# A change to a kernel

A Trainium2 kernel in raw Bass for eight cores. Each change is traced through the code before it is run; then its result is given, and at the end why.

## The inputs

From the reference program:

~~~python
D_MODEL = 1024
BATCH = 8
SEQ = 4096
DEPTH = 2
N_MIXERS = 2
N_A = (DEPTH + 1) // 2
N_B = DEPTH // 2
D_FF = 2816
LRU_WIDTH = D_MODEL
LRU_HEADS = 4
LRU_BLOCK = LRU_WIDTH // LRU_HEADS
CONV_WIDTH = 4
LRU_C = 8.0
HEAD_DIM = 64
N_Q_HEADS = D_MODEL // HEAD_DIM
N_KV_HEADS = 2
Q_PER_KV = N_Q_HEADS // N_KV_HEADS
WINDOW = 128
ATTN_BLOCK = WINDOW
QKV_WIDTH = (N_Q_HEADS + 2 * N_KV_HEADS) * HEAD_DIM
RMS_EPS = 1e-6
NEG_INF = -1e30
kernel_name = "hybrid_rglru_swa_sink_macaron"
def setup_inputs(seed: int = 0) -> dict:
    key = jax.random.key(seed)
    ks = iter(jax.random.split(key, 40))
    f32 = jnp.float32
    def nrm(shape, fan_in):
        return jax.random.normal(next(ks), shape, f32) * (fan_in ** -0.5)
    def gain(shape):
        return 1.0 + 0.05 * jax.random.normal(next(ks), shape, f32)
    def bias(shape):
        return 0.01 * jax.random.normal(next(ks), shape, f32)
    x = jax.random.normal(next(ks), (BATCH, SEQ, D_MODEL), f32)
    norm_ffn = gain((DEPTH, 2, 2, D_MODEL))
    norm_mix = gain((DEPTH, 2, D_MODEL))
    ffn_w_gate = nrm((DEPTH, 2, D_MODEL, D_FF), D_MODEL)
    ffn_w_up = nrm((DEPTH, 2, D_MODEL, D_FF), D_MODEL)
    ffn_w_down = nrm((DEPTH, 2, D_FF, D_MODEL), D_FF)
    lru_w_in = nrm((N_A, D_MODEL, 2 * LRU_WIDTH), D_MODEL)
    lru_b_in = bias((N_A, 2 * LRU_WIDTH))
    lru_conv_w = nrm((N_A, CONV_WIDTH, LRU_WIDTH), CONV_WIDTH)
    lru_conv_b = bias((N_A, LRU_WIDTH))
    lru_w_a = nrm((N_A, LRU_HEADS, LRU_BLOCK, LRU_BLOCK), LRU_BLOCK)
    lru_b_a = bias((N_A, LRU_WIDTH))
    lru_w_i = nrm((N_A, LRU_HEADS, LRU_BLOCK, LRU_BLOCK), LRU_BLOCK)
    lru_b_i = bias((N_A, LRU_WIDTH))
    a0 = jax.random.uniform(next(ks), (N_A, LRU_WIDTH), f32, 0.81, 0.998)
    base = a0 ** (1.0 / LRU_C)
    lru_lambda = jnp.log(base) - jnp.log1p(-base)
    lru_w_out = nrm((N_A, LRU_WIDTH, D_MODEL), LRU_WIDTH)
    lru_b_out = bias((N_A, D_MODEL))
    attn_w_qkv = nrm((N_B, D_MODEL, QKV_WIDTH), D_MODEL)
    attn_b_qkv = bias((N_B, QKV_WIDTH))
    attn_sinks = jax.random.normal(next(ks), (N_B, N_Q_HEADS), f32)
    attn_w_o = nrm((N_B, N_Q_HEADS * HEAD_DIM, D_MODEL), N_Q_HEADS * HEAD_DIM)
    attn_b_o = bias((N_B, D_MODEL))
    return {"x": x, "norm_ffn": norm_ffn, "norm_mix": norm_mix,
            "ffn_w_gate": ffn_w_gate, "ffn_w_up": ffn_w_up, "ffn_w_down": ffn_w_down,
            "lru_w_in": lru_w_in, "lru_b_in": lru_b_in, "lru_conv_w": lru_conv_w,
            "lru_conv_b": lru_conv_b, "lru_w_a": lru_w_a, "lru_b_a": lru_b_a,
            "lru_w_i": lru_w_i, "lru_b_i": lru_b_i, "lru_lambda": lru_lambda,
            "lru_w_out": lru_w_out, "lru_b_out": lru_b_out,
            "attn_w_qkv": attn_w_qkv, "attn_b_qkv": attn_b_qkv, "attn_sinks": attn_sinks,
            "attn_w_o": attn_w_o, "attn_b_o": attn_b_o}
~~~

## The kernel

This version passes the check below. Parts that the changes do not touch are left out, as marked.

~~~python
import numpy as np
from contextlib import ExitStack
import concourse.bass as bass
import concourse.mybir as mybir
from concourse.bass_utils import run_bass_kernel_spmd
F32 = mybir.dt.float32
BF16 = mybir.dt.bfloat16
I32 = mybir.dt.int32
AF = mybir.ActivationFunctionType
ALU = mybir.AluOpType
AX = mybir.AxisListType
D = 1024
SEQ = 4096
DFF = 2816
NCH = 8
NFF = 22
# ... lines 17 to 22 stand in the diff
NCORES = 8
NS = 2
NWS = 8
WCOLS = 2048
OFFSET = 100.0
WINDOW_OPS = 16
QUANT = 16
RANK_PE = (0, 1)
RANK_EV = (1, 0)
SILU = "tanh"
# ... lines 33 to 39 stand in the diff
WM_LIN, WM_LG, WM_LOUT, WM_AQ, WM_AKV, WM_AO = 0, 8, 12, 16, 20, 21
STAGES = ("ffn0", "lru", "ffn1", "ffn2", "attn", "ffn3")
HOP = 0.13
DMA_PIECE = 1.6
DMA_LAND = 2.4
MM_TAIL = 0.17
TABLE = 1.28
SERVES = dict(ln=(6,), exp=(0, 6), tanh=(0, 18, 11, 2), silu=(18,), gelu=(11,), sig=(2,), sqrt=(3,))
class Sem:
    def __init__(self, nc, es, name):
        self.h = es.enter_context(nc.semaphore(name))
        self.v = 0
class Res:
    __slots__ = ("lw", "rd")
    def __init__(self):
# ... lines 55 to 73 stand in the diff
        o.cls = NS * self.seg[o.s] + o.s
        o.kind = self.kind
        o.preds, o.succs, o.prio, o.end, o.done = set(), [], 0.0, 0.0, False
        for k in o.reads:
            st = self.res.setdefault(k, [None, []])
            if st[0] is not None:
                o.preds.add(st[0])
        for k in o.writes:
            st = self.res.setdefault(k, [None, []])
            if st[0] is not None:
                o.preds.add(st[0])
            o.preds.update(st[1])
        for k in o.writes:
            self.res[k] = [o.i, []]
        for k in o.reads:
            if k not in o.writes:
                self.res[k][1].append(o.i)
        o.preds.discard(o.i)
        if piece is not None:
            self.users[piece] += 1
        self.ops.append(o)
        return o
# ... lines 96 to 99 left out
def schedule(rec, offset, nws, window):
# ... lines 101 to 122 left out
    tab = None
    order = []
    total = len(ops)
    while len(order) < total:
        best = None
        for e in engines:
            fe = free[e]
            for s in range(NS):
# ... lines 131 to 134 left out
                while p < n and seen < window:
# ... lines 136 to 143 left out
                    pc = o.piece
# ... lines 145 to 161 left out
        _, o, st = best
        pc = o.piece
        if pc is not None and pc not in slot_of:
# ... lines 165 to 191 left out
    return order, ring, slot_of, max(o.end for o in ops)
class Emitter:
    def __init__(self, nc, es):
        self.nc = nc
        self.eng = dict(pe=nc.tensor, act=nc.scalar, dve=nc.vector, pool=nc.gpsimd, sp=nc.sync)
        self.esem = {k: Sem(nc, es, "s_" + k) for k in self.eng}
# ... lines 198 to 204 left out
    def wait(self, en, sem, val):
        w = self.waited[en]
        if w.get(sem, 0) >= val:
            return
        self.eng[en].wait_ge(sem.h, val)
        w[sem] = val
    def put(self, en, fn, reads, writes, dsem=None):
        need = {}
        for k in reads:
            r = self.R(k)
            if r.lw is not None and need.get(r.lw[0], 0) < r.lw[1]:
                need[r.lw[0]] = r.lw[1]
        for k in writes:
            r = self.R(k)
            if r.lw is not None and need.get(r.lw[0], 0) < r.lw[1]:
                need[r.lw[0]] = r.lw[1]
            for s, v in r.rd.items():
                if need.get(s, 0) < v:
                    need[s] = v
        for s, v in need.items():
            self.wait(en, s, v)
        ins = fn(self.eng[en])
        if dsem is not None:
            dsem.v += 16
            ins.then_inc(dsem.h, 16)
            tok = (dsem, dsem.v)
        else:
            sem = self.esem[en]
            sem.v += 1
            ins.then_inc(sem.h, 1)
            tok = (sem, sem.v)
        for k in writes:
            r = self.R(k)
            r.lw = tok
            r.rd = {}
        for k in reads:
            r = self.R(k)
            if r.rd.get(tok[0], 0) < tok[1]:
                r.rd[tok[0]] = tok[1]
def act_t(n, psum=True, ptr=0):
    return (0.168 if psum else 0.203) + 0.093 * ptr + n / 1200.0
def build_program(stages=STAGES, ntiles=NT, offset=OFFSET):
# ... lines 247 to 259 left out
    with ExitStack() as es:
        def sb(name, shape, dt):
            return es.enter_context(nc.sbuf_tensor(name, shape, dt))
        X = [sb(f"X{s}", [128, NCH, T], F32) for s in range(NS)]
        XN = [sb(f"XN{s}", [128, NCH, T], BF16) for s in range(NS)]
        BIG = [sb(f"BIG{s}", [128, 5632], F32) for s in range(NS)]
        HY = [sb(f"HY{s}", [128, NCH, T], BF16) for s in range(NS)]
        FB = [sb(f"FB{s}", [128, NCH, T], F32) for s in range(NS)]
        SQ = [sb(f"SQ{s}", [128, NCH, T], BF16) for s in range(NS)]
        SG = [sb(f"SG{s}", [128, 2, T], F32 if SILU != "silu" else BF16) for s in range(NS)]
        NR = [sb(f"NR{s}", [128, 3, 128], F32) for s in range(NS)]
        SEL = sb("SEL", [128, 4], BF16 if SPLIT else F32)
# ... lines 272 to 297 stand in the diff
        QUARTC = sb("QUARTC", [128, 1], F32)
        PSALL = es.enter_context(nc.psum_tensor("psall", [128, 8 * 512], F32))
        PS = [PSALL[:, i * 512:(i + 1) * 512] for i in range(8)]
        E = Emitter(nc, es)
        wsem = [Sem(nc, es, f"w{i}") for i in range(NWS)]
        hsem = [Sem(nc, es, f"h{i}") for i in range(NWS)]
        isem = [[Sem(nc, es, f"xi{s}_{i}") for i in range(NCH)] for s in range(NS)]
        ssem = [Sem(nc, es, f"st{i}") for i in range(NWS)]
        xsem = [[Sem(nc, es, f"xl{s}_{i}") for i in range(NCH)] for s in range(NS)]
        osem = [[Sem(nc, es, f"xo{s}_{i}") for i in range(NCH)] for s in range(NS)]
        asem = [[Sem(nc, es, f"xa{s}_{i}") for i in range(NCH)] for s in range(NS)]
        csem = [Sem(nc, es, f"cst{i}") for i in range(2)]
        E.put("sp", lambda e: e.dma_start(out=PV[:, :], in_=pvec[:, :]), [], ["PV"], dsem=csem[0])
        E.put("sp", lambda e: e.dma_start(out=BC[:, :], in_=bcast[:, :]), [], ["BC"], dsem=csem[1])
        for en in ("act", "dve", "pool"):
            for c in csem:
                E.wait(en, c, c.v)
        E.put("dve", lambda e: e.memset(ONES[:, :], 1.0), [], ["ONES"])
# ... lines 316 to 332 stand in the diff
              ["CL"], ["CL"])
        E.put("dve", lambda e: e.tensor_scalar(out=CL[:, 8:16], in0=CL[:, 0:8], scalar1=-8.0, scalar2=None,
                                               op0=ALU.mult), ["CL"], ["CL"])
        E.put("dve", lambda e: e.tensor_scalar(out=CL[:, 16:24], in0=CL[:, 0:8], scalar1=-16.0, scalar2=None,
                                               op0=ALU.mult), ["CL"], ["CL"])
        E.put("dve", lambda e: e.tensor_scalar(out=CL[:, 24:32], in0=PV[:, BA:BA + 8], scalar1=0.5, scalar2=None,
                                               op0=ALU.mult), ["PV"], ["CL"])
        E.put("dve", lambda e: e.tensor_scalar(out=CL[:, 32:40], in0=PV[:, BI:BI + 8], scalar1=0.5, scalar2=None,
                                               op0=ALU.mult), ["PV"], ["CL"])
        E.put("dve", lambda e: e.tensor_scalar(out=CL[:, 40:48], in0=CL[:, 0:8], scalar1=-4.0, scalar2=None,
                                               op0=ALU.mult), ["CL"], ["CL"])
        E.put("dve", lambda e: e.memset(MHALF[:, :], -0.5), [], ["MHALF"])
        E.put("dve", lambda e: e.memset(QUARTC[:, :], 0.25), [], ["QUARTC"])
# ... lines 346 to 360 stand in the diff
                op=ALU.add), ["IDENT"], ["ROWS"])
        rt = 1.0
        if SPLIT:
            E.put("dve", lambda e: e.tensor_reduce(
                out=KEYS, in_=IDENT[:, :].rearrange("p (g r) -> p g r", r=32)[:, :, 0:3], axis=AX.X, op=ALU.add),
                ["IDENT"], [("BIG", 0, 0)])
            E.put("dve", lambda e: e.tensor_scalar(out=SEL[:, :], in0=KEYS, scalar1=rt, scalar2=None, op0=ALU.mult),
                  [("BIG", 0, 0)], ["SEL"])
            E.put("dve", lambda e: e.memset(KEEP[:, 0:1], -1), [], ["KEEP"])
            E.put("dve", lambda e: e.memset(KEEP[:, 1:2], -256), [], ["KEEP"])
            for j, (hi, lo) in ((0, (-65536, 0)), (1, (-256, -65536))):
                for c, v in ((0, hi), (1, lo)):
                    E.put("dve", lambda e, c=c, v=v: e.memset(ROWI[:, 0:1], v), [], [("BIG", 0, 1)])
                    E.put("dve", lambda e, j=j, c=c: e.copy_predicated(
                        KEEP[:, c:c + 1], ROWS[:, j:j + 1].bitcast(I32), ROWI[:, 0:1]),
                        ["ROWS", ("BIG", 0, 1)], ["KEEP"])
# ... lines 377 to 380 left out
        for en in ("act", "pe", "pool"):
            E.wait(en, E.esem["dve"], E.esem["dve"].v)
        E.wait("pe", E.esem["pool"], E.esem["pool"].v)
        rec = Recorder()
        slot_of = {}
        bank_i = [0] * NS
        def nb(s):
            b = 4 * s + bank_i[s] % 4
            bank_i[s] += 1
            return b
        def nb2(s):
            if bank_i[s] % 2:
                bank_i[s] += 1
            b = 4 * s + bank_i[s] % 4
            bank_i[s] += 2
            return b
        def wv(p, lo, hi):
            return W[:, slot_of[p], lo:hi]
        def piece_src(key):
# ... lines 400 to 406 left out
            base = dict(lin=WM_LIN, lg=WM_LG, lout=WM_LOUT, aq=WM_AQ, akv=WM_AKV, ao=WM_AO)[kind]
            r = base + (key[2] if len(key) > 2 else 0)
            return wmix[r], bmix[r], (1024 if kind == "lg" else 2048), ("m", r)
        def mm(out_ap, pairs, reads, writes, piece=None, start=True, stop=True):
            n = len(pairs)
            cost = sum(f / 2400.0 + 0.0025 for _, _, f in pairs)
            def fn(e):
                ins = None
                for i, (l, r, _) in enumerate(pairs):
                    la = wv(*l) if isinstance(l, tuple) else l
                    ra = wv(*r) if isinstance(r, tuple) else r
                    ins = nc.tensor.matmul(out_ap, lhsT=la, rhs=ra, start=(start and i == 0),
                                           stop=(stop and i == n - 1))
                return ins
            rec.add("pe", fn, reads, writes, occ=cost, lat=cost + MM_TAIL, piece=piece)
        def act(out, in_, func, reads, writes, n=T, psum=True, ptr=0, tab=None, **kw):
            t = act_t(n, psum, ptr)
            rec.add("act", lambda e: e.activation(out=out, in_=in_, func=func, **kw), reads, writes,
                    occ=t - 0.095, lat=t, tab=tab)
        def dve(fn, reads, writes, t):
            rec.add("dve", fn, reads, writes, occ=max(t - 0.09, 0.06), lat=t)
        def dma(en, sem, out, in_, reads, writes, accum=False, lat=4.0):
            if accum:
                rec.add(en, lambda e: e.dma_start(out=out, in_=in_, accum_op=ALU.add), reads, writes, occ=1.5, lat=lat,
                        dsem=sem)
            else:
                rec.add(en, lambda e: e.dma_start(out=out, in_=in_), reads, writes, occ=0.1, lat=lat, dsem=sem)
        def rows(name, s, n=NCH):
            return [(name, s, c) for c in range(n)]
        def bigu(s, lo, hi):
            return [("BIG", s, u) for u in range(lo // 256, (hi - 1) // 256 + 1)]
        def rstd(s, src, name, eps):
            b1 = nb(s)
            def fn(e):
                ins = None
                for kc in range(NCH):
                    for g in range(4):
                        ins = nc.tensor.matmul(PS[b1][32 * g:32 * g + 32, 0:128], lhsT=ONES[:, 0:32],
                                               rhs=src[:, kc, g * 128:(g + 1) * 128], start=(kc == 0), stop=(kc == 7),
                                               tile_position=(0, 32 * g))
                return ins
            rec.add("pe", fn, rows(name, s) + ["ONES"], [("PS", b1)], occ=0.65, lat=0.65 + MM_TAIL)
            V, Y, Z = (NR[s][:, i, :] for i in range(3))
            rV, rY, rZ = (("NR", s, i) for i in range(3))
# ... lines 451 to 471 left out
            if SPLIT:
                Yi, Zi, Vi = Y.bitcast(I32), Z.bitcast(I32), V.bitcast(I32)
                dve(lambda e: e.tensor_scalar(out=Zi, in0=Yi, scalar1=KEEP[:, 0:1], scalar2=None,
                                              op0=ALU.bitwise_and), [rY], [rZ], 0.24)
                dve(lambda e: e.tensor_scalar(out=Vi, in0=Yi, scalar1=KEEP[:, 1:2], scalar2=None,
                                              op0=ALU.bitwise_and), [rY], [rV], 0.24)
                YB = Y.bitcast(BF16)[:, 0:128]
                dve(lambda e: e.tensor_tensor(out=YB, in0=Z, in1=V, op=ALU.subtract), [rZ, rV], [rY], sm)
            b2 = nb(s)
            def bc(e):
                ins = None
                for g in range(4):
                    ins = nc.tensor.matmul(PS[b2][:, g * 128:(g + 1) * 128],
                                           lhsT=SEL[:, g:g + 1].broadcast_to([128, 128]),
                                           rhs=(YB if SPLIT else Y), start=True, stop=True)
                return ins
            rec.add("pe", bc, [rY, "SEL"], [("PS", b2)], occ=0.33 if SPLIT else 1.05,
# ... lines 489 to 494 stand in the diff
        def norm_in(s, gcol):
            if not sq_ready[s]:
                for kc in range(NCH):
                    act(SQ[s][:, kc, :], X[s][:, kc, :], AF.Square, [("X", s, kc)], [("SQ", s, kc)], psum=False)
            sq_ready[s] = False
            b = norm_stats(s)
            for kc in range(NCH):
                dve(lambda e, kc=kc: e.scalar_tensor_tensor(
                    out=XN[s][:, kc, :], in0=X[s][:, kc, :], scalar=PV[:, gcol + kc:gcol + kc + 1],
                    in1=PS[b], op0=ALU.mult, op1=ALU.mult),
                    [("X", s, kc), ("PS", b)], [("XN", s, kc)], 0.742)
        def norm_out(s, gt, gcol, presq, final=None, eps=EPS):
            b = norm_stats(s, eps)
            for i in range(NCH):
                if final is not None:
# ... lines 510 to 512 left out
                    dma("pool", asem[s][i], outT3[:, i, final * T:(final + 1) * T], FB[s][:, i, :],
# ... lines 514 to 524 left out
        def early_io(s, k):
            for i in range(NCH):
                dma("pool" if HW else "sp", osem[s][i], outT3[:, i, k * T:(k + 1) * T], X[s][:, i, :], [("X", s, i)], [("OUT", s, i)],
                    lat=16.0)
            if k + NS < ntiles:
                for i in range(NCH):
                    dma("pool" if HW else "sp", xsem[s][i], X[s][:, i, :], xT3[:, i, (k + NS) * T:(k + NS + 1) * T], [], [("X", s, i)],
                        lat=16.0)
# ... lines 533 to 551 left out
        def out_proj(s, k, kind, bcol, gt, gcol, presq, final=None):
            for ip in range(4):
                p = rec.new_piece((kind, k, ip))
                for i2 in range(2):
# ... lines 556 to 558 left out
                    act(FB[s][:, i, :], PS[bf], AF.Identity, [("PS", bf)], [("FB", s, i)], ptr=1,
                        bias=PV[:, bcol + i:bcol + i + 1], scale=1.0)
# ... lines 561 to 628 left out
        def lru(s, k, presq, final=None):
# ... lines 630 to 640 left out
            def inproj(hd):
                Yv, PREv, rY, rPRE = Ys[hd % 2], PREs[hd % 2], rYs[hd % 2], rPREs[hd % 2]
                for cc in range(2):
# ... lines 644 to 649 left out
                    act(Yv[:, cc, :], PS[by], AF.Gelu_apprx_tanh, [("PS", by)], rY[cc], ptr=1, tab="gelu",
                        bias=PV[:, BIN + c:BIN + c + 1], scale=1.0)
                    act(PREv[:, cc, 3:3 + T], PS[bp], AF.Identity, [("PS", bp)], rPRE, ptr=1,
                        bias=PV[:, BIN + 8 + c:BIN + 8 + c + 1], scale=1.0)
            inproj(0)
            for hd in range(4):
# ... lines 656 to 658 left out
                for cc in range(2):
# ... lines 660 to 662 left out
                    act(XBv[:, cc, :], PREv[:, cc, 3:3 + T], AF.Identity, rPRE, rXBs[cc], psum=False, ptr=2,
                        scale=PV[:, CW + 3 * 8 + c:CW + 3 * 8 + c + 1], bias=PV[:, CB + c:CB + c + 1])
# ... lines 665 to 678 left out
                for oc in range(2):
# ... lines 680 to 686 left out
                    act(FB[s][:, oc, :], PS[br], AF.Tanh, [("PS", br)], [("FB", s, oc)], ptr=1, tab="tanh",
                        bias=CL[:, 24 + c:24 + c + 1], scale=0.5)
                    act(FB[s][:, 4 + oc, :], PS[bi], AF.Tanh, [("PS", bi)], [("FB", s, 4 + oc)], ptr=1, tab="tanh",
                        bias=CL[:, 32 + c:32 + c + 1], scale=0.5)
# ... lines 691 to 697 left out
                for oc in range(2):
                    act(Mm[oc], Rr[oc], AF.Exp, rR[oc], rM[oc], psum=False, ptr=2, tab="exp",
                        scale=CL[:, 8 + cs[oc]:8 + cs[oc] + 1], bias=CL[:, 8 + cs[oc]:8 + cs[oc] + 1])
                    act(Rr[oc], Rr[oc], AF.Exp, rR[oc], rR[oc], psum=False, ptr=2, tab="exp",
                        scale=CL[:, 40 + cs[oc]:40 + cs[oc] + 1], bias=CL[:, 40 + cs[oc]:40 + cs[oc] + 1])
                for oc in range(2):
                    act(Mm[oc], Mm[oc], AF.Sqrt, rM[oc], rM[oc], psum=False, ptr=1, tab="sqrt",
                        bias=QUARTC[:, 0:1], scale=-0.25)
                for oc in range(2):
                    dve(lambda e, oc=oc, Ii=Ii: e.scalar_tensor_tensor(
                        out=Ii[oc], in0=Ii[oc], scalar=1.0, in1=XBv[:, oc, :], op0=ALU.add, op1=ALU.mult),
                        rI[oc] + rXBs[oc], rI[oc], 0.745)
                    dve(lambda e, oc=oc, Ii=Ii, Mm=Mm: e.tensor_tensor(out=Ii[oc], in0=Ii[oc], in1=Mm[oc], op=ALU.mult),
                        rI[oc] + rM[oc], rI[oc], 0.692)
                for oc in range(2):
                    dve(lambda e, oc=oc, Ii=Ii, Mm=Mm, Rr=Rr, cs=cs: e.tensor_tensor_scan(
                        out=Mm[oc], data0=Rr[oc], data1=Ii[oc], initial=HST[:, cs[oc]:cs[oc] + 1],
                        op0=ALU.mult, op1=ALU.add), rR[oc] + rI[oc] + [("HST", cs[oc])], rM[oc], 1.268)
                    dve(lambda e, oc=oc, Mm=Mm, cs=cs: e.tensor_copy(out=HST[:, cs[oc]:cs[oc] + 1],
                                                                     in_=Mm[oc][:, T - 1:T]),
                        rM[oc], [("HST", cs[oc])], 0.141)
                for oc in range(2):
                    dve(lambda e, oc=oc, Mm=Mm, cs=cs, Yv=Yv: e.tensor_tensor(out=HY[s][:, cs[oc], :], in0=Mm[oc],
# ... lines 721 to 858 stand in the diff
                if 0 <= i - 1 < NSTEP:
# ... lines 860 to 866 stand in the diff
            rec.cur = s
            for i in range(NCH):
                dma("sp", isem[s][i], X[s][:, i, :], xT3[:, i, s * T:(s + 1) * T],
                    [("X", s - 1, NCH - 1)] if s else [], [("X", s, i)], lat=12.0)
        for k in range(ntiles):
            s = rec.cur = k % NS
            sq_ready[s] = False
# ... lines 874 to 879 stand in the diff
                elif st == "lru":
                    lru(s, k, presq, final)
                elif st == "attn":
                    attn(s, k, presq, final)
                if not st.startswith("ffn"):
                    rec.seg[s] += 1
        order, ring, slots, span = schedule(rec, offset, NWS, WINDOW_OPS)
        slot_of.update(slots)
        left = list(rec.users)
        state = dict(issued=0)
        kept = set()
        pending = []
        def store(upto):
            while pending and pending[0][0] <= upto:
                i, scr, ncols, name = pending.pop(0)
                slot = i % NWS
                E.put("sp", lambda e: e.dma_start(out=scr[:, 0:ncols], in_=W[:, slot, 0:ncols]),
                      [("W", slot)], [("SCR",) + name], dsem=ssem[slot])
        def issue():
            while state["issued"] < len(ring):
                i = state["issued"]
                if i == FIRST_W:
                    E.wait("pool", isem[0][NCH - 1], 16)
# ... lines 903 to 906 left out
                if HW and name in kept:
                    E.put("sp", lambda e: e.dma_start(out=W[:, slot, 0:ncols], in_=scr[:, 0:ncols]),
                          [("SCR",) + name], [("W", slot)], dsem=hsem[slot])
                else:
                    E.put("pool", lambda e: e.dma_start(out=W[:, slot, 0:ncols], in_=src[:, 0:ncols]),
                          [], [("W", slot)], dsem=wsem[slot])
# ... lines 913 to 917 left out
        for o in order:
            if o.en == "sp":
                E.put(o.en, o.fn, o.reads, o.writes, dsem=o.dsem)
        issue()
        for o in order:
            if o.en == "sp":
                continue
            rd = list(o.reads)
            if o.piece is not None:
                rd.append(("W", slot_of[o.piece]))
            E.put(o.en, o.fn, rd, o.writes, dsem=o.dsem)
            if o.piece is not None:
                left[o.piece] -= 1
                if left[o.piece] == 0:
                    issue()
        store(len(ring))
        for i in range(NWS):
            E.wait("sp", ssem[i], ssem[i].v)
        for s in range(NS):
# ... lines 937 to 942 stand in the diff
    return w.reshape(k // 128, 128, n).transpose(1, 0, 2)
def _cols(v):
    return np.ascontiguousarray(v.reshape(-1, 128).T)
def prepare_shared(inp):
    f = np.float32
    g = {k: np.asarray(v, dtype=f) for k, v in inp.items() if k != "x"}
    wgu = np.empty((4, NFF, 128, 2048), f)
    wdn = np.empty((4, 16, 128, 1408), f)
    for l in range(2):
        for w in range(2):
# ... lines 953 to 1021 left out
~~~

## The check

Each version is built for the chip and then run in the instruction-level simulator with its race detector on. The run must end, and the outputs must be finite and agree with the reference within bounds. A version can fail by a data race, a semaphore race, a deadlock, NaN or inf, wrong values, a read of memory that it has not written, or a refusal by the build. The simulator fills memory that was never written with NaN and refuses most reads of bytes that still belong to an earlier tile. The race detector takes semaphore waits and drains, with what follows from them, as order. Queue order serves between TensorE's matmuls and transposes, except in the row-tile case below; on another engine it does not order a compute instruction's write after an earlier compute instruction's read, whatever the distance. It also counts as data races, when nothing orders them, two engines on one PSUM bank and 32-partition quadrant, reads included; two matmuls from different row tiles of one tiling mode into one bank and quadrant; and two Pool instructions in which different Q7 cores both read or both write the same 16 partitions, the cores being counted from each operand's start partition. A wait on an engine's compute instruction covers its earlier compute instructions. Most reads of SBUF or PSUM bytes last written under another tensor's name are refused, padding included.

## Change 1, to the kernel above

~~~diff
--- before.py
+++ after.py
@@ -17,6 +17,7 @@
 T = 512
 NT = SEQ // T
 EPS = 1e-6
+SCALE = 0.125
 RS_MAGIC = float(0x5F1FFFF9)
 RS_A = 2.38924456
 RS_C = 0.5 * 0.703952253
@@ -33,7 +34,6 @@
 HW = True
 ROOT = "newton"
 SPLIT = True
-ATT2 = False
 STORE_LAG = 4
 FIRST_W = 2
 NF, NM, BIN, CW, CB, BA, BI, LAM, BO, BQ, BK, AO, NPV = 0, 64, 96, 112, 144, 152, 160, 168, 176, 184, 192, 200, 208
@@ -55,19 +55,21 @@
         self.lw = None
         self.rd = {}
 class Op:
-    __slots__ = ("i", "s", "en", "fn", "reads", "writes", "occ", "lat", "tab", "piece", "dsem", "preds", "nsucc",
+    __slots__ = ("tag", "i", "s", "en", "fn", "reads", "writes", "occ", "lat", "tab", "piece", "dsem", "preds", "nsucc",
                  "prio", "cls", "kind", "end", "done", "succs")
 class Recorder:
     def __init__(self):
         self.ops = []
         self.res = {}
         self.cur = 0
+        self.tag = ""
         self.users = []
         self.seg = [0] * NS
         self.kind = 0
         self.pkeys = []
     def add(self, en, fn, reads=(), writes=(), occ=0.6, lat=None, tab=None, piece=None, dsem=None):
         o = Op()
+        o.tag = self.tag
         o.i, o.s, o.en, o.fn = len(self.ops), self.cur, en, fn
         o.reads, o.writes = tuple(reads), tuple(writes)
         o.occ, o.lat, o.tab, o.piece, o.dsem = occ, (occ if lat is None else lat), tab, piece, dsem
@@ -272,26 +274,24 @@
         MHALF = sb("MHALF", [128, 1], F32)
         KEEP = sb("KEEP", [128, 2], I32)
         ROWS = sb("ROWS", [128, 4], F32)
-        ST = [sb(f"ST{s}", [128, 3, 16], F32) for s in range(NS)]
+        ST = [sb(f"ST{s}", [128, 4, 16], F32) for s in range(NS)]
         W = sb("W", [128, NWS, WCOLS], BF16)
         PV = sb("PV", [128, NPV], F32)
         BC = sb("BC", [128, 144], F32)
         CG = sb("CG", [128, 64], F32)
-        CL = sb("CL", [128, 48], F32)
-        NSINK = sb("NSINK", [128, 16], F32)
-        NSMAX = sb("NSMAX", [128, 1], F32)
+        CL = sb("CL", [128, 56], F32)
         ONES = sb("ONES", [128, 128], BF16)
         IDENT = sb("IDENT", [128, 128], BF16)
-        MASK = sb("MASK", [128, 256], BF16)
-        MASK0 = sb("MASK0", [128, 256], BF16)
-        MTMP = BIG[0][:, 0:256]
+        MC = sb("MC", [128, 128], BF16)
+        MP = sb("MP", [128, 128], BF16)
+        LE = sb("LE", [128, 128], F32)
         KEYS = BIG[0][:, 0:4]
         ROWI = BIG[0][:, 256:260].bitcast(I32)
         RT = [HY[s][:, 0:2, :].rearrange("p c t -> p (c t)").bitcast(F32) for s in range(NS)]
         HST = sb("HST", [128, 8], F32)
         CARRY = sb("CARRY", [128, 8, 4], F32)
-        KC = sb("KC", [128, 128], BF16)
-        VC = sb("VC", [128, 2, 128], BF16)
+        KC = sb("KC", [128, 256], BF16)
+        VC = sb("VC", [128, 128], BF16)
         EPSC = sb("EPSC", [128, 1], F32)
         EPSC4 = sb("EPSC4", [128, 1], F32)
         ONEC = sb("ONEC", [128, 1], F32)
@@ -316,17 +316,12 @@
         E.put("dve", lambda e: e.memset(HST[:, :], 0.0), [], [("HST", c) for c in range(8)])
         E.put("dve", lambda e: e.memset(CARRY[:, :, :], 0.0), [], [("CARRY", c) for c in range(8)])
         E.put("dve", lambda e: e.memset(KC[:, :], 0.0), [], ["KC"])
-        E.put("dve", lambda e: e.memset(VC[:, :, :], 0.0), [], ["VC"])
-        E.put("dve", lambda e: e.memset(MTMP, 0.0), [], [("BIG", 0, 0)])
+        E.put("dve", lambda e: e.memset(VC[:, :], 0.0), [], ["VC"])
         E.put("dve", lambda e: e.memset(EPSC[:, :], EPS), [], ["EPSC"])
         E.put("dve", lambda e: e.memset(EPSC4[:, :], 4.0 * EPS), [], ["EPSC4"])
         E.put("dve", lambda e: e.memset(ONEC[:, :], 1.0), [], ["ONEC"])
         E.put("dve", lambda e: e.tensor_scalar(out=CG[:, :], in0=PV[:, NF:NF + 64], scalar1=0.5, scalar2=None,
                                                op0=ALU.mult), ["PV"], ["CG"])
-        E.put("dve", lambda e: e.tensor_scalar(out=NSINK[:, :], in0=BC[:, 128:144], scalar1=-1.0, scalar2=None,
-                                               op0=ALU.mult), ["BC"], ["NSINK"])
-        E.put("dve", lambda e: e.tensor_reduce(out=NSMAX[:, :], in_=NSINK[:, :], axis=AX.X, op=ALU.min),
-              ["NSINK"], ["NSMAX"])
         E.put("act", lambda e: e.activation(out=CL[:, 0:8], in_=PV[:, LAM:LAM + 8], func=AF.Exp, scale=-1.0),
               ["PV"], ["CL"])
         E.put("act", lambda e: e.activation(out=CL[:, 0:8], in_=CL[:, 0:8], func=AF.Ln, bias=1.0, scale=1.0),
@@ -346,15 +341,19 @@
         E.put("pool", lambda e: e.affine_select(out=IDENT[:, :], in_=ONES[:, :], pattern=[[-1, 128]],
                                                 compare_op=ALU.is_equal, fill=0.0, base=0, channel_multiplier=1),
               ["ONES"], ["IDENT"])
-        E.put("pool", lambda e: e.affine_select(out=MTMP, in_=MTMP, pattern=[[1, 256]],
-                                                compare_op=ALU.is_ge, fill=-30000.0, base=-1, channel_multiplier=-1),
-              [("BIG", 0, 0)], [("BIG", 0, 0)])
-        E.put("pool", lambda e: e.affine_select(out=MASK[:, :], in_=MTMP, pattern=[[-1, 256]],
-                                                compare_op=ALU.is_ge, fill=-30000.0, base=128, channel_multiplier=1),
-              [("BIG", 0, 0)], ["MASK"])
-        E.put("pool", lambda e: e.affine_select(out=MASK0[:, :], in_=MASK[:, :], pattern=[[1, 256]],
-                                                compare_op=ALU.is_ge, fill=-30000.0, base=-128, channel_multiplier=0),
-              ["MASK"], ["MASK0"])
+        E.put("pool", lambda e: e.affine_select(out=MC[:, :], in_=ONES[:, :], pattern=[[1, 128]],
+                                                compare_op=ALU.is_ge, fill=0.0, base=0, channel_multiplier=-1),
+              ["ONES"], ["MC"])
+        E.put("pool", lambda e: e.affine_select(out=MP[:, :], in_=ONES[:, :], pattern=[[-1, 128]],
+                                                compare_op=ALU.is_ge, fill=0.0, base=-1, channel_multiplier=1),
+              ["ONES"], ["MP"])
+        E.put("dve", lambda e: e.memset(LE[:, :], 1.0), [], ["LE"])
+        E.put("pool", lambda e: e.affine_select(out=LE[:, :], in_=LE[:, :], pattern=[[-1, 128]],
+                                                compare_op=ALU.is_ge, fill=0.0, base=0, channel_multiplier=1),
+              ["LE"], ["LE"])
+        E.put("dve", lambda e: e.tensor_scalar(out=CL[:, 48:56], in0=PV[:, BQ:BQ + 8], scalar1=SCALE, scalar2=None,
+                                               op0=ALU.mult), ["PV"], ["CL"])
+        E.wait("dve", E.esem["pool"], E.esem["pool"].v)
         for j in range(3):
             E.put("dve", lambda e, j=j: e.tensor_reduce(
                 out=ROWS[:, j:j + 1], in_=IDENT[:, :].rearrange("p (g r) -> p g r", r=32)[:, :, j], axis=AX.X,
@@ -489,6 +488,7 @@
                     lat=(0.33 if SPLIT else 1.05) + MM_TAIL)
             return b2
         def norm_stats(s, eps=EPS):
+            rec.tag = rec.tag.split("/")[0] + "/n"
             return rstd(s, SQ[s], "SQ", eps)
         sq_ready = [False] * NS
         xn_ready = [False] * NS
@@ -721,138 +721,138 @@
                                                                               in1=Yv[:, oc, :], op=ALU.mult),
                         rM[oc] + rY[oc], [("HY", s, cs[oc])], 0.682)
             out_proj(s, k, "lout", BO, PV, NM + 8, presq, final)
-        SCALE = 0.125
         NB_ = T // 128
+        NEE = 4
+        NPT = 4
         def attn(s, k, presq, final=None):
             BIGb = BIG[s][:, :].bitcast(BF16)
-            QZ = BIGb[:, 0:8192].rearrange("p (c h t) -> p c h t", c=8, h=2)
-            KT = BIGb[:, 8192:8192 + 128 + T]
-            VP = BIGb[:, 8832:8832 + (NB_ + 1) * 256].rearrange("p (b h m) -> p b h m", b=NB_ + 1, h=2)
-            rQ = [bigu(s, c * 512, (c + 1) * 512) for c in range(8)]
-            rQZ = bigu(s, 0, 4096)
-            rKT = bigu(s, 4096, 4416)
-            rVP = bigu(s, 4416, 4416 + (NB_ + 1) * 128)
-            EEs = [FB[s][:, kk, :].bitcast(BF16).rearrange("p (h q) -> p h q", h=4) for kk in range(3)]
-            PTs = [FB[s][:, 3 + kk, :].bitcast(BF16).rearrange("p (a q) -> p a q", a=8) for kk in range(3)]
-            rEE = [("FB", s, kk) for kk in range(3)]
-            rPT = [("FB", s, 3 + kk) for kk in range(3)]
+            Q = BIGb[:, 0:4096].rearrange("p (c t) -> p c t", c=8)
+            KZ = BIGb[:, 4096:4096 + 2 * (128 + T)].rearrange("p (h t) -> p h t", h=2)
+            V = BIGb[:, 5632:5632 + (NB_ + 1) * 128].rearrange("p (b m) -> p b m", b=NB_ + 1)
+            EEs = [BIGb[:, 6656 + 1024 * i:6656 + 1024 * i + 520].rearrange("p (h q) -> p h q", h=4)
+                   for i in range(NEE)]
+            PTs = [FB[s][:, 2 * i:2 * i + 2, :].bitcast(BF16).rearrange("p w (g a q) -> p w g a q", g=2, a=4)
+                   for i in range(NPT)]
+            rQ = [bigu(s, c * 256, (c + 1) * 256) for c in range(8)]
+            rKZ = bigu(s, 2048, 2688)
+            rV = bigu(s, 2816, 3136)
+            rEE = [bigu(s, 3328 + 512 * i, 3840 + 512 * i) for i in range(NEE)]
             norm_in(s, NM + 16)
             if final is not None:
                 early_io(s, final)
-            dve(lambda e: e.memset(QZ[64:128, :, 0, :], 0.0), [], rQZ, 3.47)
-            dve(lambda e: e.memset(QZ[0:64, :, 1, :], 0.0), [], rQZ, 3.47)
-            dve(lambda e: e.memset(VP[:, 1:NB_ + 1, 0, 64:128], 0.0), [], rVP, 0.27)
-            dve(lambda e: e.memset(VP[:, 1:NB_ + 1, 1, 0:64], 0.0), [], rVP, 0.27)
-            dve(lambda e: e.tensor_copy(out=KT[:, 0:128], in_=KC[:, :]), ["KC"], rKT, 0.19)
-            dve(lambda e: e.tensor_copy(out=VP[:, 0, :, :], in_=VC[:, :, :]), ["VC"], rVP, 0.22)
+            dve(lambda e: e.memset(KZ[64:128, 0, :], 0.0), [], rKZ, 0.6)
+            dve(lambda e: e.memset(KZ[0:64, 1, :], 0.0), [], rKZ, 0.6)
+            dve(lambda e: e.tensor_copy(out=KZ[:, :, 0:128], in_=KC[:, :].rearrange("p (h t) -> p h t", h=2)), ["KC"],
+                rKZ, 0.25)
+            dve(lambda e: e.tensor_copy(out=V[:, 0, :], in_=VC[:, :]), ["VC"], rV, 0.19)
             p = rec.new_piece(("akv", k))
             b = nb(s)
             mm_x(s, b, p, 0)
-            act(KT[:, 128:128 + T], PS[b], AF.Identity, [("PS", b)], rKT, ptr=1, bias=PV[:, BK:BK + 1], scale=1.0)
+            act(KZ[0:64, 0, 128:128 + T], PS[b][0:64, :], AF.Identity, [("PS", b)], rKZ, ptr=1, bias=PV[0:64, BK:BK + 1],
+                scale=1.0)
+            act(KZ[64:128, 1, 128:128 + T], PS[b][64:128, :], AF.Identity, [("PS", b)], rKZ, ptr=1,
+                bias=PV[64:128, BK:BK + 1], scale=1.0)
             b = nb(s)
             for blk in range(NB_):
                 mm(PS[b][:, blk * 128:(blk + 1) * 128],
                    [(XN[s][:, kc, blk * 128:(blk + 1) * 128], (p, 1024 + kc * 128, 1024 + (kc + 1) * 128), 128)
                     for kc in range(NCH)], rows("XN", s), [("PS", b)], piece=p)
-            PSv = PS[b].rearrange("p (b m) -> p b m", b=NB_)
             dve(lambda e: e.tensor_tensor(
-                out=VP[:, 1:NB_ + 1, 0, 0:64], in0=PSv[:, :, 0:64],
-                in1=BC[:, 0:64].unsqueeze(1).broadcast_to([128, NB_, 64]), op=ALU.add), [("PS", b)], rVP, 0.424)
-            dve(lambda e: e.tensor_tensor(
-                out=VP[:, 1:NB_ + 1, 1, 64:128], in0=PSv[:, :, 64:128],
-                in1=BC[:, 64:128].unsqueeze(1).broadcast_to([128, NB_, 64]), op=ALU.add), [("PS", b)], rVP, 0.425)
-            dve(lambda e: e.tensor_copy(out=KC[:, :], in_=KT[:, T:T + 128]), rKT, ["KC"], 0.196)
-            dve(lambda e: e.tensor_copy(out=VC[:, :, :], in_=VP[:, NB_, :, :]), rVP, ["VC"], 0.22)
+                out=V[:, 1:NB_ + 1, :], in0=PS[b].rearrange("p (b m) -> p b m", b=NB_),
+                in1=BC[:, 0:128].unsqueeze(1).broadcast_to([128, NB_, 128]), op=ALU.add), [("PS", b)], rV, 0.686)
+            dve(lambda e: e.tensor_copy(out=KC[:, :].rearrange("p (h t) -> p h t", h=2), in_=KZ[:, :, T:T + 128]), rKZ,
+                ["KC"], 0.25)
+            dve(lambda e: e.tensor_copy(out=VC[:, :], in_=V[:, NB_, :]), rV, ["VC"], 0.19)
             for pq in range(4):
                 p = rec.new_piece(("aq", k, pq))
                 for c2 in range(2):
                     c = 2 * pq + c2
                     b = nb(s)
                     mm_x(s, b, p, c2 * 1024)
-                    act(QZ[0:64, c, 0, :], PS[b][0:64, :], AF.Identity, [("PS", b)], rQ[c], ptr=1,
-                        bias=PV[0:64, BQ + c:BQ + c + 1], scale=1.0)
-                    act(QZ[64:128, c, 1, :], PS[b][64:128, :], AF.Identity, [("PS", b)], rQ[c], ptr=1,
-                        bias=PV[64:128, BQ + c:BQ + c + 1], scale=1.0)
+                    act(Q[:, c, :], PS[b], AF.Identity, [("PS", b)], rQ[c], ptr=1, bias=CL[:, 48 + c:49 + c],
+                        scale=SCALE)
             steps = [(n, g) for n in range(NB_) for g in range(4)]
             NSTEP = len(steps)
             def phaseA(i):
                 n, g = steps[i]
-                kk = i % 3
-                b = nb2(s)
-                mk = MASK0 if (k == 0 and n == 0) else MASK
+                kk = i % NEE
                 for hp in range(2):
                     c = 2 * g + hp
-                    for hf in range(2):
-                        mm(PSALL[:, (b + hp) * 512 + hf * 256:(b + hp) * 512 + (hf + 1) * 256],
-                           [(QZ[:, c, hf, n * 128:(n + 1) * 128], KT[:, n * 128:n * 128 + 256], 256),
-                            (IDENT[:, :], mk[:, :], 256)],
-                           rQ[c] + rKT + ["IDENT"], [("PS", b + hp)])
-                for hp in range(2):
-                    bank = b + hp
-                    mxc = 0 if hp == 0 else 14
-                    ngc = 1 if hp == 0 else 15
-                    dve(lambda e, bank=bank, mxc=mxc: e.tensor_reduce(
-                        out=ST[s][:, kk, mxc:mxc + 1], in_=PS[bank], axis=AX.X, op=ALU.max),
-                        [("PS", bank)], [("ST", s, kk, 0, hp)], 0.685)
-                    dve(lambda e, mxc=mxc, ngc=ngc: e.tensor_scalar(
-                        out=ST[s][:, kk, ngc:ngc + 1], in0=ST[s][:, kk, mxc:mxc + 1], scalar1=-SCALE,
-                        scalar2=NSMAX[:, 0:1], op0=ALU.mult, op1=ALU.min),
-                        [("ST", s, kk, 0, hp)], [("ST", s, kk, 1, hp)], 0.214)
+                    b = nb(s)
+                    S4 = PS[b].rearrange("p (h w j) -> p h w j", h=2, w=2)
+                    S2 = PS[b].rearrange("p (h r) -> p h r", h=2)
+                    mm(PS[b], [(Q[:, c, n * 128:(n + 1) * 128], KZ[:, :, n * 128:n * 128 + 256], 512)], rQ[c] + rKZ,
+                       [("PS", b)])
+                    if k == 0 and n == 0:
+                        dve(lambda e, S4=S4: e.memset(S4[:, :, 0, :], -30000.0), [], [("PS", b)], 0.42)
+                    dve(lambda e, S4=S4: e.copy_predicated(
+                        S4[:, :, 0, :], LE[:, :].bitcast(I32).unsqueeze(1).broadcast_to([128, 2, 128]), S4[:, :, 1, :]),
+                        [("PS", b)], [("PS", b)], 0.45)
+                    dve(lambda e, S4=S4, c=c: e.tensor_copy(out=S4[:, :, 1, 0], in_=BC[:, 128 + 2 * c:130 + 2 * c]),
+                        [("PS", b)], [("PS", b)], 0.15)
+                    dve(lambda e, S2=S2, hp=hp: e.tensor_reduce(
+                        out=ST[s][:, kk, hp:hp + 1], in_=S2[:, :, 0:129], axis=AX.XY, op=ALU.max, negate=True),
+                        [("PS", b)], [("ST", s, kk, 0, hp)], 0.42)
                     for hf in range(2):
                         hh = 2 * hp + hf
-                        rec.add("act", lambda e, bank=bank, hf=hf, hh=hh, ngc=ngc: e.activation(
-                            out=EEs[kk][:, hh, :], in_=PSALL[:, bank * 512 + hf * 256:bank * 512 + (hf + 1) * 256],
-                            func=AF.Exp, bias=ST[s][:, kk, ngc:ngc + 1], scale=SCALE,
+                        rec.add("act", lambda e, S2=S2, hf=hf, hh=hh, hp=hp: e.activation(
+                            out=EEs[kk][:, hh, 0:129], in_=S2[:, hf, 0:129],
+                            func=AF.Exp, bias=ST[s][:, kk, hp:hp + 1], scale=1.0,
                             accum_out=ST[s][:, kk, 2 + hh:3 + hh]),
-                            [("PS", bank), ("ST", s, kk, 1, hp)],
-                            [("EE", s, kk, hh), ("ST", s, kk, 2, hh)] + ([rEE[kk]] if hh == 0 else []),
-                            occ=0.60, lat=0.67, tab="exp")
-                    rec.add("act", lambda e, hp=hp, ngc=ngc: e.activation(
-                        out=ST[s][:, kk, 6 + 2 * hp:8 + 2 * hp],
-                        in_=BC[:, 128 + 4 * g + 2 * hp:128 + 4 * g + 2 * hp + 2],
-                        func=AF.Exp, bias=ST[s][:, kk, ngc:ngc + 1], scale=1.0),
-                        [("ST", s, kk, 1, hp)], [("ST", s, kk, 3, hp)], occ=0.2, lat=0.296, tab="exp")
+                            [("PS", b), ("ST", s, kk, 0, hp)],
+                            [("EE", s, kk, hh), ("ST", s, kk, 2, hh)] + (rEE[kk] if hh == 0 else []),
+                            occ=0.48, lat=0.57, tab="exp")
             def phaseB(i):
-                n, g = steps[i]
-                kk = i % 3
-                dve(lambda e: e.tensor_tensor(out=ST[s][:, kk, 10:14], in0=ST[s][:, kk, 2:6],
-                                              in1=ST[s][:, kk, 6:10], op=ALU.add),
-                    [("ST", s, kk, 2, hh) for hh in range(4)] + [("ST", s, kk, 3, hp) for hp in range(2)],
-                    [("ST", s, kk, 4)], 0.154)
-                dve(lambda e: e.reciprocal(out=ST[s][:, kk, 10:14], in_=ST[s][:, kk, 10:14]),
-                    [("ST", s, kk, 4)], [("ST", s, kk, 4)], 0.178)
+                kk = i % NEE
+                dve(lambda e: e.reciprocal(out=ST[s][:, kk, 10:14], in_=ST[s][:, kk, 2:6]),
+                    [("ST", s, kk, 2, hh) for hh in range(4)], [("ST", s, kk, 4)], 0.178)
                 for hh in range(4):
                     dve(lambda e, hh=hh: e.tensor_scalar(
-                        out=EEs[kk][:, hh, :], in0=EEs[kk][:, hh, :], scalar1=ST[s][:, kk, 10 + hh:11 + hh],
+                        out=EEs[kk][:, hh, 0:128], in0=EEs[kk][:, hh, 0:128], scalar1=ST[s][:, kk, 10 + hh:11 + hh],
                         scalar2=None, op0=ALU.mult),
-                        [("EE", s, kk, hh), ("ST", s, kk, 4)], [("EE", s, kk, hh)], 0.283)
+                        [("EE", s, kk, hh), ("ST", s, kk, 4)], [("EE", s, kk, hh)], 0.22)
             def phaseB2(i):
-                kk = i % 3
+                kk = i % NEE
                 bt = nb(s)
-                PTb = PS[bt].bitcast(BF16)
+                PTb = PS[bt].bitcast(BF16)[:, 0:512]
+                P3 = PTb.rearrange("p (a q) -> p a q", a=4)
+                j = (i // 2) % NPT
+                pp, pc = PTs[j][:, 0, i % 2, :, :], PTs[j][:, 1, i % 2, :, :]
+                rp, rc = ("PT", s, j, 0, i % 2), ("PT", s, j, 1, i % 2)
+                fbp = [("FB", s, 2 * j)] if i % 2 == 0 else []
+                fbc = [("FB", s, 2 * j + 1)] if i % 2 == 0 else []
                 def emit_tr(e):
                     ins = None
                     for hh in range(4):
-                        for k2 in range(2):
-                            a_ = hh * 2 + k2
-                            ins = nc.tensor.transpose(PTb[:, a_ * 128:(a_ + 1) * 128],
-                                                      EEs[kk][:, hh, k2 * 128:(k2 + 1) * 128], IDENT[:, :])
+                        ins = nc.tensor.transpose(PTb[:, hh * 128:(hh + 1) * 128], EEs[kk][:, hh, 0:128], IDENT[:, :])
                     return ins
-                rec.add("pe", emit_tr, [rEE[kk], "IDENT"] + [("EE", s, kk, hh) for hh in range(4)], [("PS", bt)],
-                        occ=8 * 0.058, lat=8 * 0.058 + MM_TAIL)
-                act(PTs[kk], PTb.rearrange("p (a q) -> p a q", a=8), AF.Copy, [("PS", bt)], [rPT[kk]], n=1024)
+                rec.add("pe", emit_tr, rEE[kk] + ["IDENT"] + [("EE", s, kk, hh) for hh in range(4)], [("PS", bt)],
+                        occ=4 * 0.058, lat=4 * 0.058 + MM_TAIL)
+                dve(lambda e: e.tensor_tensor(out=pc, in0=P3, in1=MC[:, :].unsqueeze(1).broadcast_to([128, 4, 128]),
+                                              op=ALU.mult), [("PS", bt)], [rc] + fbc, 0.686)
+                act(pp, P3, AF.Copy, [("PS", bt)], [rp] + fbp, n=512)
+                rec.add("pool", lambda e: e.tensor_tensor(
+                    out=pp, in0=pp, in1=MP[:, :].unsqueeze(1).broadcast_to([128, 4, 128]), op=ALU.mult), [rp], [rp],
+                    occ=1.2, lat=1.3)
             def phaseC(i):
                 n, g = steps[i]
-                kk = i % 3
+                j = (i // 2) % NPT
+                pt = PTs[j].rearrange("p w g (c f) q -> p w (g c) f q", f=2)
                 bo = nb(s)
-                for ci in range(2):
-                    mm(PS[bo][:, ci * 128:(ci + 1) * 128],
-                       [(VP[:, n + k2, hf, :], PTs[kk][:, (ci * 2 + hf) * 2 + k2, :], 128)
-                        for hf in range(2) for k2 in range(2)],
-                       rVP + [rPT[kk]], [("PS", bo)])
-                act(HY[s][:, 2 * g:2 * g + 2, n * 128:(n + 1) * 128],
-                    PS[bo][:, 0:256].rearrange("p (c q) -> p c q", c=2), AF.Copy,
-                    [("PS", bo)], [("HY", s, 2 * g), ("HY", s, 2 * g + 1)], n=256)
+                def fn(e):
+                    ins = None
+                    for w in range(2):
+                        for hf in range(2):
+                            ins = nc.tensor.matmul(PS[bo][64 * hf:64 * hf + 64, :],
+                                                   lhsT=V[:, n + w, 64 * hf:64 * hf + 64], rhs=pt[:, w, :, hf, :],
+                                                   start=(w == 0), stop=(w == 1), tile_position=(0, 64 * hf))
+                    return ins
+                rec.add("pe", fn, rV + [("FB", s, 2 * j), ("FB", s, 2 * j + 1)] +
+                        [("PT", s, j, w, g2) for w in range(2) for g2 in range(2)], [("PS", bo)],
+                        occ=0.64, lat=0.64 + MM_TAIL)
+                act(HY[s][:, 2 * g - 2:2 * g + 2, n * 128:(n + 1) * 128],
+                    PS[bo].rearrange("p (c q) -> p c q", c=4), AF.Copy,
+                    [("PS", bo)], [("HY", s, c) for c in range(2 * g - 2, 2 * g + 2)], n=512)
             for i in range(NSTEP + 4):
                 if i < NSTEP:
                     phaseA(i)
@@ -860,7 +860,7 @@
                     phaseB(i - 1)
                 if 0 <= i - 2 < NSTEP:
                     phaseB2(i - 2)
-                if 0 <= i - 4 < NSTEP:
+                if 0 <= i - 4 < NSTEP and (i - 4) % 2:
                     phaseC(i - 4)
             out_proj(s, k, "ao", AO, PV, NM + 24, presq, final)
         for s in range(min(NS, ntiles)):
@@ -874,6 +874,7 @@
             for si, st in enumerate(stages):
                 last = si + 1 == len(stages)
                 presq = not last
+                rec.tag = f"{k}.{st}"
                 final = k if last else None
                 if st.startswith("ffn"):
                     ffn(s, k, int(st[3]), presq, final)
@@ -937,6 +938,8 @@
             for i in range(NCH):
                 E.wait("sp", osem[s][i], osem[s][i].v)
                 E.wait("sp", asem[s][i], asem[s][i].v)
+    build_program.span = span
+    build_program.order = order
     return nc
 def _tile_kn(w):
     k, n = w.shape
~~~

### Trace

1. Hunks in order.
- `SCALE` moves to module level; `ATT2` is removed.
- `Op.tag` and `Recorder.tag` are labels only.
- `ST` grows to [128,4,16] and `CL` to 56 columns. `NSINK`, `NSMAX`, `MASK`, `MASK0`, `MTMP` go. `MC`, `MP` (bf16) and `LE` (fp32) come. `KC` becomes [128,256], `VC` [128,128].
- Setup: the `MTMP` memset and the sink ops are removed.
- Setup: Pool builds `MC`, `MP`, `LE`; `CL[:,48:56]` holds the scaled Q bias; DVE gains a wait on the Pool semaphore.
- `norm_stats` sets a tag.
- `attn` is rewritten: `Q`, `KZ`, `V`, `EEs` in `BIG`, `PTs` in `FB`, one bank per head pair, keys `("PT",...)`.
- `phaseC` runs on odd steps only.
- Tag and `build_program` attributes.

2. Space and layout. SBUF per partition: +128 B for `ST`, +32 B for `CL`, masks 1024 B before and 256+256+512 after, `KC`+`VC` 768 B both times. Growth is small. `BIGb` has 11264 bf16 elements; key unit u covers 512 of them. `Q` 0:4096 is units 0-7. `KZ` 4096:5376 is units 8-10, and `bigu(s,2048,2688)` gives 8..10. `V` 5632:6272 is units 11-12, and `bigu(s,2816,3136)` gives 11..12. `EEs[i]` start at 6656, 7680, 8704, 9728, the last ending at 10248; `rEE[i]` gives units 13-14, 15-16, 17-18, 19-20. The ranges are disjoint and in bounds.

3. Setup order. `MC`, `MP` read `ONES` through its key; `LE` is memset on DVE and rewritten by Pool under `"LE"`. `E.wait("dve", E.esem["pool"], ...)` covers the unkeyed DVE reads of `LE` and `MC`. Do the three Pool selects clash with each other? Both `MC` and `MP` read `ONES` from partition 0, so core k reads partitions 16k..16k+15 in each; no two different cores share a group. The later Pool multiply reads `MP` without a key, but before it Pool waits on DVE's semaphore through `E.wait(en, E.esem["dve"], ...)`, after DVE has waited on Pool's. `CL[:,48:56]` is written on DVE before `E.wait(en, E.esem["dve"], ...)` for "act". The removed `MTMP` memset leaves `KEYS` and `ROWI`, each written before being read. Whether lines left out use `ATT2` or `NSMAX` cannot be seen.

4. Masks. `LE`: p − j ≥ 0 gives 1 for j ≤ p. With p the query and j the key, `copy_predicated` puts the current-block score at j ≤ p and keeps the previous-block score at j > p, which is the 128-key window. After the transpose the partition is j and the free index q: `MC` is 1 for q ≥ j (current), `MP` is 1 for j ≥ q+1 (previous). They partition the merged row exactly.

5. Scores. `KZ[:,0]` holds K on partitions 0-63 and zeros above; `KZ[:,1]` the reverse. The memsets clear the off halves, `KC` fills columns 0:128, ACT fills 128:640. The matmul has 2×256 = 512 output columns, one bank. For n=3 the slice is 384:640, in bounds. The sink is written to `S4[:,:,1,0]`, columns 128 and 384, after the predicated copy has read them (both keyed on `("PS", b)`), from `BC[:,128+2c:130+2c]`; c=7 gives 142:144. Q is scaled by `scale=SCALE` with a scaled bias, and the sink is unscaled, as before. The accumulated sum over 0:129 includes the sink. For k=0, n=0 the previous half is −30000, giving weights 0.

6. Operand legality of `copy_predicated`. The line is `e.copy_predicated(S4[:, :, 0, :], LE..., S4[:, :, 1, :])`: output in PSUM, mask in SBUF, data in PSUM. The Trainium skill, "PSUM — Partial Sum Buffer", states that a VectorE instruction may take at most one tensor input from PSUM and reads a second as zeros without error. Is the output a second input? The setup use, `copy_predicated(KEEP[:, c:c + 1], ROWS..., ROWI[:, 0:1])`, declares reads of the mask and data only, and writes of `KEEP`. On that shape there is one PSUM input and a 4-byte PSUM write, which is legal. How the builder counts the destination, the Trainium skill does not say; a refusal here remains a risk, as does the broadcast mask.

7. `phaseB2`, step 0. The transposes write `("PS", bt)`. Then:
- `dve(... tensor_tensor(out=pc, in0=P3, ...), [("PS", bt)], [rc] + fbc, 0.686)`
- `act(pp, P3, AF.Copy, [("PS", bt)], [rp] + fbp, n=512)`
Both list the bank as a read only. In `Emitter.put`, a read waits on `r.lw` alone, the PE token; `r.rd` is consulted only for writes. In `Recorder.add`, reads take only `st[0]` as predecessor. So no edge comes from the bank key.

8. Do the written keys link them? Step 0: j=0, DVE writes `("PT",s,0,1,0)` and `("FB",s,1)`; ACT writes `("PT",s,0,0,0)` and `("FB",s,0)`. Step 1: DVE `("PT",s,0,1,1)`, ACT `("PT",s,0,0,1)`, no FB keys. Step 7: j=3, keys `(3,1,1)` and `(3,0,1)`. Step 15: j = 7 % 4 = 3, the same. The sets are disjoint on every trip. Both instructions read columns 0:512 of bank `bt` on all 128 partitions. The same PSUM page states that a ScalarE read with a VectorE read on one bank and quadrant raises the collision error, and the check counts that as a race. The old code had a single reader, the ACT copy.

9. Could an incidental wait order them? ACT waits on DVE's semaphore for the Exp ops, which need the `tensor_reduce` of `phaseA`; a wait covers earlier DVE instructions. The order would hold, for example, if ACT ran an Exp whose reduce was emitted after the `pc` multiply, before its own copy; or if DVE waited on an Exp emitted after the copy before multiplying. Both become ready when the transposes end, and the record order puts them adjacent. For steps 14 and 15 no later `phaseA` of that stream exists: the loop trips i=16, 17 run `phaseB(15)`, `phaseB2(14)`, `phaseB2(15)` only. The scheduler body is partly left out, and the other stream adds waits, but the pair occurs 16 × 8 = 128 times, and one uncovered pair suffices. The bank conflict stands.

10. Other cross-engine bank use. In `phaseA` all DVE ops precede the Exp through `("ST",s,kk,0,hp)`, and the reduce follows the PSUM writes by key; both Exps are ACT. The next PE write of the bank waits on all readers via `r.rd`. Closed.

11. `phaseC`. Step 1: g=1, j=0, `HY[:,0:4]`; step 3: g=3, j=1, `HY[:,4:8]`. Index (g c) gives chunk 2·(g−1)+…, matching. The two column tiles write partitions 0-63 and 64-127, different quadrants, each with its own `start` at w=0, so the bits do not clash. Rewrites of `PT` slot j wait on the earlier matmul via the `PT` keys, which also cover the Pool multiply. `V[:, n+w]` reaches 4 of 5 blocks. Whether the V column half 64·hf matches the head order rests on left-out host code, but it mirrors the old `VP` layout.

12. Weighing. Values, layout and setup trace correctly. A build refusal at `copy_predicated` or the `negate`/`AX.XY` reduce would come first but is not shown by the printed lines. The unordered DVE and ACT reads of bank `bt` in `phaseB2` follow from the printed keys and recur on every step. The forecast is a PSUM bank conflict reported as a data race.

Verdict before the run: it fails with a data race (chance of passing: 6 in 100).

### Result

The version failed with a data race.

~~~text
PsumBankConflict: PSUM bank conflict (core 0): DVE READ(psall) and the earlier Activation READ(psall) both use PSUM bank 2, partitions 0-31, and nothing orders them: the earlier instruction is Activation instruction #439 and engine DVE is only synchronized with Activation instructions through #434.
Prior Instruction I-8359 : ACT Activation out=[dt.bfloat16@FB0_set:[[8192, 128], [1, 512]]] in=[dt.bfloat16@psall_set+2048:[[8192, 128], [1, 512]], 0, 1, 0] func=ActivationFunctionType.Copy  update:S[s_act]++1
Current Instruction I-8357 : DVE TensorTensor out=[dt.bfloat16@FB0_set+1024:[[8192, 128], [1, 512]]] in=[dt.bfloat16@psall_set+2048:[[8192, 128], [1, 512]], dt.bfloat16@MC_set:[[128, 128], [0, 4], [1, 128]]] op=AluOpType.mult  update:S[s_dve]++1
~~~

## Trying a fix

Trace step 8 found this. Activation #439 (I-8359) is the `pp` copy, the DVE TensorTensor (I-8357) the `pc` multiply; both read bank 2 at psall+2048, and DVE has waited only through #434. One reader must claim the `("PS", bt)` key as a write.

~~~diff
--- before.py
+++ after.py
@@ -831,5 +831,5 @@
                 dve(lambda e: e.tensor_tensor(out=pc, in0=P3, in1=MC[:, :].unsqueeze(1).broadcast_to([128, 4, 128]),
                                               op=ALU.mult), [("PS", bt)], [rc] + fbc, 0.686)
-                act(pp, P3, AF.Copy, [("PS", bt)], [rp] + fbp, n=512)
+                act(pp, P3, AF.Copy, [("PS", bt)], [rp, ("PS", bt)] + fbp, n=512)
                 rec.add("pool", lambda e: e.tensor_tensor(
                     out=pp, in0=pp, in1=MP[:, :].unsqueeze(1).broadcast_to([128, 4, 128]), op=ALU.mult), [rp], [rp],
~~~

The copy now takes the multiply as a predecessor, and `put` makes ACT wait for the multiply's DVE count. The next PE write of the bank waits for ACT, which implies the multiply. Edges follow record order, so no cycle arises, and no memory or semaphore is added. A changed schedule could still expose a hidden fault in odd steps, whose `PT` writes carry no `FB` key, or wrong values; neither looks likely from the trace. Chance of passing: 85 in 100.

The patched version passed the check.

The run confirms the added order on `("PS", bt)` and shows no second fault; the patched version was not run on a chip. The patch cures the fault and gives up the overlap of the two reads: the copy follows the multiply, and the Pool multiply follows both. The cause's "One reader must claim" is too strict: any edge, or one evacuation to SBUF, would serve.

## Why change 1 failed

The rule comes from the check's text and the Trainium skill, "PSUM — Partial Sum Buffer": ScalarE and VectorE may not use one bank and quadrant unordered, reads included. Before the change the ACT copy was the sole reader of that transpose bank, so waiting on the last writer was enough.

On a chip the results would be at risk: by that page, reads that overlap in time raise `PSUM_COLLISION` and mostly return wrong data (not run).

The trace in hindsight. Steps 7 and 8 decided it.

Three small errors. Step 9: trips 16, 17 "run `phaseB(15)`, `phaseB2(14)`, `phaseB2(15)` only"; trip 17 also runs `phaseC(13)`. Step 9 also says that "no later `phaseA` of that stream exists"; that holds only within one `attn` call, since the stream runs `attn` again for tile k + 2 while tiles remain. Step 11: `V[:, n+w]` "reaches 4 of 5 blocks"; indices 0 to 4 reach all five.

Step 9 rested partly on left-out scheduler lines and argued from steps 14 and 15; the reported pair, in slot j=0 at an even step, is step 0 or 8. Step 11 also leaned on left-out code.

The build accepted `copy_predicated` on PSUM and the `negate` reduce (steps 6, 12), and the patched version keeps both; chip behaviour there is not run.

To carry over. When a change gives a PSUM bank a second reader on another engine, check whether the dependency tracker orders read against read; where reads wait only on the last writer, a ScalarE and a VectorE reader of one bank and quadrant need some wait that orders them, for example through an added edge, or a single evacuation to SBUF in their place.
